# A change to a kernel

A Trainium2 kernel in raw Bass. Each change is traced through the code before it is run; then its result is given, and at the end why.

## The inputs

From the reference program:

~~~python
D_MODEL = 1024
BATCH = 1
SEQ = 128
DEPTH = 2
DEC_BATCH = 1
DEC_SEQ = 512
PAST_LEN = 128
GRID_W = 64
N_MIXERS = 2
N_DA = (DEPTH + 1) // 2
N_ML = DEPTH // 2
DA_HEADS = 8
DA_DK = 64
DA_DV = 2 * DA_DK
DA_QK = DA_HEADS * 2 * DA_DK
DA_V = DA_HEADS * DA_DV
ML_HEADS = 4
ML_DK = D_MODEL // 2 // ML_HEADS
ML_DV = D_MODEL // ML_HEADS
ML_QK = ML_HEADS * ML_DK
ML_V = ML_HEADS * ML_DV
ML_GATES = 2 * 2 * ML_HEADS
ML_IN = 2 * ML_QK + 2 * ML_V + ML_GATES
ML_CHUNK = 64
CONV_W = 3
D_FF = 2816
Q_BLOCK = 128
ROPE_THETA = 10000.0
ALPHA = (2 * DEPTH) ** 0.25
BETA = (8 * DEPTH) ** -0.25
EPS = 1e-5
kernel_name = 'hybrid_diffattn_mlstm_dit_step'
~~~

The reference program's inputs, by name, type and shape:

~~~text
x_prompt: float32 [1, 128, 1024]
x_sample: float32 [1, 512, 1024]
c: float32 [1, 1024]
cache_k: float32 [1, 1, 128, 8, 2, 64]
cache_v: float32 [1, 1, 128, 8, 128]
state_C: float32 [1, 1, 2, 4, 128, 256]
state_n: float32 [1, 1, 2, 4, 128]
state_m: float32 [1, 1, 2, 4]
c_ctx: float32 [1024]
ada_w: float32 [2, 1024, 6144]
ada_b: float32 [2, 6144]
ln_g: float32 [2, 2, 1024]
ln_b: float32 [2, 2, 1024]
da_w_qkv: float32 [1, 1024, 3072]
da_lam: float32 [1, 4, 64]
da_subln: float32 [1, 128]
da_w_o: float32 [1, 1024, 1024]
ml_w_in: float32 [1, 1024, 3088]
ml_conv_w: float32 [1, 3, 1024]
ml_conv_b: float32 [1, 1024]
ml_b_gate: float32 [1, 16]
ml_norm_w: float32 [1, 4, 256]
ml_w_out: float32 [1, 1024, 1024]
ffn_w_up: float32 [2, 1024, 5632]
ffn_conv_w: float32 [2, 3, 5632]
ffn_conv_b: float32 [2, 5632]
ffn_w_down: float32 [2, 2816, 1024]
~~~

## The kernel

This version passes the check below. Parts that the changes do not touch are left out, as marked.

~~~python
import math
from contextlib import ExitStack
import numpy as np
import concourse.bass as bass
from concourse import mybir
F32 = mybir.dt.float32
F32R = mybir.dt.float32r
ALU = mybir.AluOpType
ACT = mybir.ActivationFunctionType
AX = mybir.AxisListType
P = 128
D = 1024
KT = D // P
# ... lines 14 to 16 left out
TP = 644
HALF = TP // 2
# ... lines 19 to 28 left out
QSCALE = DK ** -0.5
KSCALE = MDK ** -0.5
NMOD = 6 * KT
NB = 10
NF = DEPTH * NMOD // 4 - NB
AS = 11
FS = 4
ROWS = 98
V_ADAB = 0
V_LNG = V_ADAB + DEPTH * NMOD
V_LNB = V_LNG + DEPTH * 2 * KT
V_FCW = V_LNB + DEPTH * 2 * KT
V_FCB = V_FCW + DEPTH * 2 * 3 * 2 * GH
V_MCW = V_FCB + DEPTH * 2 * 2 * GH
V_MCB = V_MCW + 3 * KT
V_SUB = V_MCB + KT
V_MNW = V_SUB + 1
V_N0 = V_MNW + KT
V_M0 = V_N0 + 2 * ML_HEADS
V_BG = V_M0 + 2 * ML_HEADS
V_LAM = V_BG + 16
V_COND = V_LAM + 4 * DK
NV = V_COND + 2 * KT
U_QKV = 0
U_WO = U_QKV + 3 * DA_HEADS
U_FFN0 = U_WO + KT
U_MLIN = U_FFN0 + 2 * (2 * GH + KT)
U_MLOUT = U_MLIN + 6 * ML_HEADS
U_FFN1 = U_MLOUT + KT
U_END = U_FFN1 + 2 * (2 * GH + KT)
# ... lines 59 to 64 stand in the diff
def _turn_uses():
    order = [("q", 0), ("k", 0)]
    for h in range(DA_HEADS):
        if h:
            order.append(("t", 5 * h - 1))
        if h < DA_HEADS - 1:
            order.append(("q", h + 1))
        order += [("v", h), ("t", 5 * h), ("t", 5 * h + 1), ("t", 5 * h + 2)]
        if h < DA_HEADS - 1:
            order.append(("k", h + 1))
        order.append(("t", 5 * h + 3))
        if h:
            order.append(("r", h - 1))
    order += [("t", 5 * DA_HEADS - 1), ("r", DA_HEADS - 1)]
    return {u: n for n, u in enumerate(order)}
USE = _turn_uses()
QT = (4, 0, 1, 2, 3)
GROWS = 100
GR = 36
G_MAX, G_E0, G_MIN, G_WS = 0, 5, 10, 15
def _ml_uses():
    order = [("a", 0), ("a", 1), ("g", 0)]
    for h in range(ML_HEADS):
        if h:
            order += [("a", 2 * h + 1), ("t", 5 * h - 1)]
        order += [("k", h), ("t", 5 * h)]
        if h:
            order.append(("c", h - 1))
        order.append(("t", 5 * h + 1))
        if h:
# ... lines 95 to 99 left out
    return {u: n for n, u in enumerate(order)}
# ... lines 101 to 106 left out
ML_ORDER = [at for _, at in sorted((_ml_unit(what, h), 6 * h + c) for h in range(ML_HEADS)
                                   for c, what in enumerate(("q", "k", "v0", "v1", "o0", "o1")))]
GCOL = ((0, 4), (32, 12), (64, 0), (96, 8))
def hybrid_step(nc, a, o):
    ctx = ExitStack()
    with ctx:
# ... lines 113 to 116 left out
        def sem(name):
            return ctx.enter_context(nc.semaphore(name))
        X = sb("X", [P, KT, TP])
# ... lines 120 to 136 left out
        sx = sb("sx", [P, TP + 2])
        ss = sb("ss", [P, TP])
        rs = sb("rs", [P, 2, HALF])
# ... lines 140 to 181 left out
        with ExitStack() as s:
# ... lines 183 to 217 left out
            hOt = [hO[:, k, :] for k in range(2)]
            gr = [O32m[0:GR, k, :] for k in range(6)]
        pj = [ps(f"pj{k}", [P, 2, 512]) for k in range(1)]
        with ExitStack() as s:
            pj.append(ps("pj1", [P, 2, 512], s))
            st_mu = ps("st_mu", [P, 2, 512], s)
            st_va = ps("st_va", [P, 2, 512], s)
        with ExitStack() as s:
            pspare = ps("pspare", [P, 2, 512], s)
            pmod = ps("pmod", [P, 4 * NB, 2], s)
            pspare1 = ps("pspare1", [P, 512], s)
            prow = [ps(f"prow{k}", [ROWS, 512], s) for k in range(2)]
        with ExitStack() as s:
            pspare2 = ps("pspare2", [P, 2, 512], s)
            pfrow = ps("pfrow", [ROWS, 512], s)
            pfmod = ps("pfmod", [P, 4 * NF, 2], s)
        with ExitStack() as s:
            psS = ps("psS", [P, 3 * 512], s)
            psT = ps("psT", [P, 2, 512], s)
            psO = ps("psO", [P, 512], s)
        with ExitStack() as s:
            mS = ps("mS", [P, 2, 512], s)
            mT = ps("mT", [P, 2, 512], s)
            mO = ps("mO", [P, 2, 512], s)
        vec_in, const_in, perm_in, rope_in, ckv_in = (
            sem(n) for n in ("vec_in", "const_in", "perm_in", "rope_in", "ckv_in"))
        w_landed = [sem(f"w_landed{k}") for k in range(2)]
        w_hi, w_lo = sem("w_hi"), sem("w_lo")
        tile_done = sem("tile_done")
        pj_copied = sem("pj_copied")
        pj_added = sem("pj_added")
        aw_landed = [sem(f"aw_landed{k}") for k in range(AS)]
        xin = [sem(f"xin{j}") for j in range(KT)]
# ... lines 251 to 256 stand in the diff
        cond_ready, rows_clear, ones_ready = sem("cond_ready"), sem("rows_clear"), sem("ones_ready")
        h32_ready, h_hi, h_ready = sem("h32_ready"), sem("h_hi"), sem("h_ready")
        o_ready, x_ready = sem("o_ready"), sem("x_ready")
        sx_ready, mu_done, musq_ready, sq_ready, ss_ready, va_done, var_ready, rstd_ready, rstd_psum, xn_ready = (
            sem(n) for n in ("sx_ready", "mu_done", "musq_ready", "sq_ready", "ss_ready", "va_done", "var_ready", "rstd_ready",
                             "rstd_psum", "xn_ready"))
        conv_ready, silu_ready, prod_ready, g_hi, g_ready = (
            sem(n) for n in ("conv_ready", "silu_ready", "prod_ready", "g_hi", "g_ready"))
        out_done, y_ready = sem("out_done"), sem("y_ready")
        lam_prod, lam_exp = sem("lam_prod"), sem("lam_exp")
        sc_done, nmax_ready, exp_ready, att_ready = (sem(n) for n in ("sc_done", "nmax_ready", "exp_ready", "att_ready"))
        t_full, t_free = sem("t_full"), sem("t_free")
        at_hi = sem("at_hi")
        roped, qk_hi, qk_ready, v_hi = (sem(n) for n in ("roped", "qk_hi", "qk_ready", "v_hi"))
        kv_out = [sem("k_out"), sem("v_out")]
        ck_split, sc_part = sem("ck_split"), sem("sc_part")
        ckc_hi = sem("ckc_hi")
        o_full, o_free, osq_ready, onorm, rms_ready = (
            sem(n) for n in ("o_full", "o_free", "osq_ready", "onorm", "rms_ready"))
        (wg_in, wg_clear, tri_in, wgh_ready, wg_ready, g_done, g_copied, ax_ready, ln_ready, lf_ready, a_ready, gm_ready, gx_ready,
         gq_ready, ab_ready, mt_full, mt_free, ms_done, ma_ready, mk_ready, me_ready, mat_hi, mo_full, mo_free,
         msq_ready, mrstd, mconv, msilu, mq_hi, ml_split, mc_hi, c0_in, c0_split, mv_full, mv_hi, mv_lo, c_out, mout_done, sig_ready) = (
            sem(n) for n in (
                "wg_in", "wg_clear", "tri_in", "wgh_ready", "wg_ready", "g_done", "g_copied", "ax_ready", "ln_ready", "lf_ready", "a_ready",
                "gm_ready", "gx_ready", "gq_ready", "ab_ready", "mt_full", "mt_free", "ms_done", "ma_ready", "mk_ready",
                "me_ready", "mat_hi", "mo_full", "mo_free", "msq_ready", "mrstd", "mconv", "msilu", "mq_hi",
                "ml_split", "mc_hi", "c0_in", "c0_split", "mv_full", "mv_hi", "mv_lo", "c_out", "mout_done", "sig_ready"))
        block = ctx.enter_context(nc.Block())
        def U(v):
# ... lines 286 to 290 left out
        def _(sp):
            sp.dma_start(vec[:, :], a["vecs"]).then_inc(vec_in, 16)
            sp.dma_start(ident[:, :], a["mats"][:, 0]).then_inc(const_in, 16)
            def load(src, pair, k, width, first=False):
                if not first:
                    sp.wait_ge(w_lo, 2 * pair + k - 1)
                sp.dma_start(wraw[k][:, 0:width], src).then_inc(w_landed[k], 16)
            def load_ada(units):
                for u in units:
                    if u >= AS:
                        sp.wait_ge(aw_used, u - AS + 1)
                    sp.dma_start(awr[u % AS][:, :, :].rearrange("p a n -> p (a n)"), a["w_ada"][u]).then_inc(aw_landed[u % AS], 16)
            def load_block(n, first=False):
                for k in range(FS):
                    if not first:
                        sp.wait_ge(fw_used, 4 * n + k - 3)
                    sp.dma_start(fwr[k][:, :, :].rearrange("p a n -> p (a n)"), a["w_ada"][bass.ds(4 * NB + 4 * n + k, 1)].rearrange(
# ... lines 308 to 310 left out
            def load_run(w, base, n, width, at=0):
                def body(i):
                    load_pair(w, base, i, width, at)
                loop(sp, n // 2, body)
# ... lines 315 to 321 left out
            for j in range(KT):
                sp.dma_start(X[:, j, :], a["xT"][:, j]).then_inc(xin[j], 16)
            load_ada(range(16, 27))
            sp.dma_start(perm[:, :], a["mats"][:, 1]).then_inc(perm_in, 16)
            sp.dma_start(rope[:, :, :], a["rope"]).then_inc(rope_in, 16)
# ... lines 327 to 330 left out
            load_qkv(4)
            load_ada(range(39, 4 * NB))
            load_qkv(5)
            load_run(a["w_qkv"], 6, 3 * DA_HEADS - 6, D, at=6)
            load_run(a["w_wo"], U_WO, KT, D)
            def load_ffn(layer, base):
                for half in range(2):
                    b = base + half * (2 * GH + KT)
                    at = (2 * layer + half) * 2 * GH
                    if layer:
                        load_run(a["w_up"], b, 2 * GH, D, at=at)
                    else:
                        for i in range(3):
                            load_pair(a["w_up"], b, i, D, at)
                        if half == 0:
                            sp.wait_ge(tile_done, b + 3)
                        load_block(7 * half, first=half == 0)
                        with sp.Fori(3, 9) as i:
                            load_pair(a["w_up"], b, i, D, at)
                            load_block(i + (7 * half - 2))
                        for i in range(9, GH):
                            load_pair(a["w_up"], b, i, D, at)
                    load_run(a["w_dn"], b + 2 * GH, KT, WMAX, at=(2 * layer + half) * KT)
            load_ffn(0, U_FFN0)
            sp.dma_start(wgf[:, :, :], a["w_gate"]).then_inc(wg_in, 16)
            sp.dma_start(trm[:, :, :], a["mats"][:, 4:6]).then_inc(tri_in, 16)
            for v, at in enumerate(ML_ORDER):
                load(a["w_mlin"][at], (U_MLIN + v) // 2, v % 2, D)
            load_run(a["w_mlout"], U_MLOUT, KT, D)
            load_ffn(1, U_FFN1)
# ... lines 361 to 368 stand in the diff
                sp.wait_ge(kv_out[w], 16 * DA_HEADS)
            sp.wait_ge(c_out, 32 * ML_HEADS)
        @block.gpsimd
        def _(pool):
            nc.gpsimd.memset(ones[:, :], 1.0)
            nc.gpsimd.memset(mean_w[:, :], 1.0 / D).then_inc(ones_ready, 1)
            def split_run(base, n, width):
                def body(i):
                    for k in range(2):
                        pool.wait_ge(w_hi, base + 2 * i + k + 1)
                        nc.gpsimd.tensor_tensor(wlo[k][:, 0:width], wraw[k][:, 0:width],
                                                whi[k][:, 0:width].bitcast(F32), ALU.subtract).then_inc(w_lo, 1)
                loop(pool, n // 2, body)
            def split_ffn(base, n, first):
                b = base + 2 * GH + KT
                for j in range(KT):
                    if j == 0:
                        pool.wait_ge(w_hi, base + first + 1)
                        nc.gpsimd.tensor_tensor(wnl[:, :], wraw[0][:, 0:D], wnh[:, :].bitcast(F32), ALU.subtract).then_inc(w_lo, 1)
                    else:
                        split_one(base + first + j, D)
                    residual(j)
                split_run(base + first + KT, 2 * GH - first - KT, D)
                split_run(base + 2 * GH, KT, WMAX)
                split_run(b, 2 * GH, D)
                out_split(b + 2 * GH, n, WMAX, 0)
            def output_lo(src, h_inst):
                def body(j):
                    pool.wait_ge(h_hi, KT * h_inst + j + 1)
                    lo, x, hi = (t[:, bass.ds(j, 1), :].rearrange("p a t -> p (a t)") for t in (Hl, src, Hh))
                    nc.gpsimd.tensor_tensor(lo, x, hi.bitcast(F32), ALU.subtract).then_inc(o_ready, 1)
                loop(pool, KT, body)
            def out_split(base, n, width, first):
                for i in range(first, KT):
                    k = i % 2
                    pool.wait_ge(w_hi, base + i + 1)
                    nc.gpsimd.tensor_tensor(wlo[k][:, 0:width], wraw[k][:, 0:width],
                                            whi[k][:, 0:width].bitcast(F32), ALU.subtract).then_inc(w_lo, 1)
# ... lines 407 to 419 left out
            def h_lo(inst):
                for j in range(KT):
                    pool.wait_ge(h_hi, KT * inst + j + 1)
                    nc.gpsimd.tensor_tensor(Hl[:, j, :], h32[j % 2][:, :], Hh[:, j, :].bitcast(F32), ALU.subtract).then_inc(h_ready, 1)
            def residual(j):
                nc.gpsimd.tensor_scalar(X[:, j, :], X[:, j, :], xa[:, j:j + 1], xb[:, j:j + 1], ALU.mult,
                                        ALU.add).then_inc(x_ready, 1)
            def split_one(v, width):
                pool.wait_ge(w_hi, v + 1)
                nc.gpsimd.tensor_tensor(wlo[v % 2][:, 0:width], wraw[v % 2][:, 0:width],
                                        whi[v % 2][:, 0:width].bitcast(F32), ALU.subtract).then_inc(w_lo, 1)
            split_one(0, D)
            split_one(1, D)
            for j in range(KT):
                pool.wait_ge(h_hi, j + 1)
                nc.gpsimd.tensor_scalar(X[:, j, :], X[:, j, :], ALPHA, None, ALU.mult).then_inc(x_scaled, 1)
            split_run(U_QKV + 2, 3 * DA_HEADS, D)
            output_lo(O32, 1)
            out_split(U_WO, 0, D, 2)
            split_run(U_FFN0, 2, D)
            h_lo(2)
            split_ffn(U_FFN0, 1, 2)
            split_run(U_MLIN, 2, D)
            h_lo(3)
            for j in range(KT):
                split_one(U_MLIN + 2 + j, D)
                residual(j)
            split_run(U_MLIN + 2 + KT, 6 * ML_HEADS - KT, D)
            output_lo(O32m, 4)
            out_split(U_MLOUT, 2, D, 2)
# ... lines 450 to 455 stand in the diff
            def tile(pair, k, ks, n_k=KT, src=None, pairs=1, read=None, spare=None):
                v = 2 * pair + k
                hi, lo = src or (Hh, Hl)
                out = pj[k if pairs == 2 else 0]
                if ks[0] == 0:
                    pe.wait_ge(w_lo, v + 1)
                    if read is None and (not isinstance(v, int) or v > 0):
                        read = (pj_copied, v)
                    if read:
                        pe.wait_ge(*read)
                for j in ks:
                    wh, wl = (w[:, j * P:(j + 1) * P] for w in spare or (whi[k], wlo[k]))
                    for n, (w, x) in enumerate(((wh, hi), (wh, lo), (wl, hi))):
                        for c in range(2):
                            last = mm(out[:, c, 0:HALF], w, x[:, j, c * HALF:(c + 1) * HALF],
                                      start=(j == 0 and n == 0), stop=(j == n_k - 1 and n == 2))
                if ks[-1] == n_k - 1:
                    last.then_inc(tile_done, 1)
            FULL = range(KT)
            def first_pair(pair, n_k, ready, base, src=None, reads=((), ())):
                for j in range(n_k):
                    pe.wait_ge(ready, base + j + 1)
                    for k in range(2):
                        tile(pair, k, [j], n_k, src, pairs=2, read=reads[k])
            def ada_block(n):
                if n > 1:
                    pe.wait_ge(row_copied, n - 1)
                for kp in range(4):
                    u = 4 * n + kp
                    pe.wait_ge(aw_landed[u % AS], 16 * (u // AS + 1))
# ... lines 486 to 507 left out
            def layer_norm_stats(n):
# ... lines 509 to 511 left out
                for c in range(2):
                    mm(st_mu[:, c, 0:HALF], mean_w[:, :], sx[:, c * HALF:(c + 1) * HALF], start=True, stop=False)
                pe.wait_ge(ss_ready, ADDS * (n + 1))
                for c in range(2):
                    mm(st_va[:, c, 0:HALF], mean_w[:, :], ss[:, c * HALF:(c + 1) * HALF], start=True, stop=False)
                pe.wait_ge(pj_added, 2 + KT * (RUNS[n] + 1))
                for c in range(2):
                    last = mm(st_mu[:, c, 0:HALF], mean_w[:, :], X[:, LAST, c * HALF:(c + 1) * HALF], start=False, stop=True)
                last.then_inc(mu_done, 1)
                pe.wait_ge(sq_ready, KT * (n + 1))
                for c in range(2):
                    last = mm(st_va[:, c, 0:HALF], mean_w[:, :], sqj[LAST % 2][:, c * HALF:(c + 1) * HALF], start=False, stop=True)
# ... lines 524 to 576 left out
            def scores(h, st):
# ... lines 578 to 589 left out
                for at, k0, k1, m in spans:
# ... lines 591 to 593 left out
                    for n, (q, kk) in enumerate(((Qh, Kh), (Qh, Kl), (Ql, Kh))):
# ... lines 595 to 615 left out
            def values_ctx(h):
# ... lines 617 to 620 left out
                for n, (v_, t_) in enumerate(((Vh, Aph), (Vh, Apl), (Vl, Aph))):
                    last = mm(psO[:, 0:CTX], v_[par][:, 5, :], t_[:, :], start=(n == 0), stop=(n == 2))
                last.then_inc(o_full, 1)
            def values_lat(h):
# ... lines 625 to 627 left out
                for c in range(5):
                    for n, (v_, t_) in enumerate(((Vh, Ah), (Vh, Al), (Vl, Ah))):
# ... lines 630 to 632 left out
            def rms(h):
                pe.wait_ge(osq_ready, h + 1)
                t_wait(USE["r", h])
                for c in range(2):
                    last = mm(psT[:, c, 0:HALF], ones[:, :], ss[:, c * HALF:(c + 1) * HALF], start=True, stop=True)
# ... lines 638 to 752 left out
            def gates(j):
                for n, (x, w) in enumerate(((Hh, wgh), (Hl, wgh), (Hh, wgl))):
                    for c in range(2):
                        last = mm(mS[0:GROWS, c, 0:HALF], w[:, j, :], x[:, j, c * HALF:(c + 1) * HALF],
# ... lines 757 to 765 left out
            def gate_tables():
                pe.wait_ge(gx_ready, 1)
                m_wait(("g", 0))
                for q, t in enumerate((3, 4, 5)):
# ... lines 770 to 774 left out
            def m_scores(h, st):
# ... lines 776 to 782 left out
                for bank, (k0, k1) in enumerate(spans):
                    for n, (q, kk) in enumerate(((mQh, mKh), (mQh, mKl), (mQl, mKh))):
# ... lines 785 to 792 left out
            def m_turn_v(h, w):
# ... lines 794 to 798 left out
                v = (h32 if h else hOt)[w]
# ... lines 800 to 806 left out
            def m_values(h, part):
# ... lines 808 to 814 left out
                for w in range(2):
# ... lines 816 to 821 left out
                    for c, (vh, vl, th, tl) in enumerate(terms):
                        for n, (v_, t_) in enumerate(((vh, th), (vh, tl), (vl, th))):
# ... lines 824 to 832 left out
            def m_mean(h):
                pe.wait_ge(mo_free, 3 * h + 3)
                m_wait(("c", h))
                for c in range(2):
                    for w in range(2):
                        last = mm(mT[:, c, 0:HALF], ones[:, :], hO[:, w, c * HALF:(c + 1) * HALF], start=(w == 0), stop=(w == 1))
                last.then_inc(mt_full, 1)
            def m_square_sum(h):
                pe.wait_ge(msq_ready, h + 1)
                m_wait(("s", h))
                for c in range(2):
                    for w, sq in enumerate((ss[:, c * HALF:(c + 1) * HALF], rs[:, c, :])):
                        last = mm(mT[:, c, 0:HALF], ones[:, :], sq, start=(w == 0), stop=(w == 1))
                last.then_inc(mt_full, 1)
            def m_head(h):
# ... lines 848 to 854 left out
                if prev:
                    unit("v0", h, range(0, 5))
                    rows(h, 1)
                    unit("v0", h, range(5, 8))
# ... lines 859 to 871 left out
                else:
                    unit("v0", h, FULL)
# ... lines 874 to 936 left out
        def _(act):
            fn = nc.scalar.activation
            def split(pair, k, width=D, guard=True):
# ... lines 940 to 942 left out
                nc.scalar.copy(whi[k][:, 0:width], wraw[k][:, 0:width]).then_inc(w_hi, 1)
            def evac(pair, k, dst, pairs=1):
                act.wait_ge(tile_done, 2 * pair + k + 1)
                nc.scalar.copy(dst.rearrange("p (a b) -> p a b", a=2), pj[k if pairs == 2 else 0][:, :, 0:HALF]
                               ).then_inc(pj_copied, 1)
            def h_build(inst, n):
                for j in range(KT):
                    act.wait_ge(xn_ready, KT * n + j + 1)
                    if j >= 2:
                        act.wait_ge(h_ready, KT * (n + 1) + j - 1)
                    for t0, t1, m in SPANS:
                        fn(h32[j % 2][:, t0:t1], X[:, j, t0:t1], ACT.Identity, scale=la[:, j, m:m + 1], bias=lb[:, j, m:m + 1])
                    act.drain()
                    nc.scalar.copy(Hh[:, j, :], h32[j % 2][:, :]).then_inc(h_hi, 1)
            def square(n, j):
# ... lines 958 to 960 left out
                fn(sqj[j % 2][:, :], X[:, j, :], ACT.Square).then_inc(sq_ready, 1)
            def layer_norm(n):
                nc.scalar.preload_act_table_set("natural_log_exp_and_others")
                act.wait_ge(mu_done, n + 1)
                fn(rs[:, :, :], st_mu[:, :, 0:HALF], ACT.Square).then_inc(musq_ready, 1)
                act.wait_ge(var_ready, n + 1)
                fn(rs[:, :, :].rearrange("p a b -> p (a b)"), sx[:, 0:TP], ACT.Ln)
                act.drain()
                fn(rs[:, :, :], rs[:, :, :], ACT.Exp, scale=-0.5).then_inc(rstd_ready, 1)
                act.drain()
                nc.scalar.copy(st_va[:, :, 0:HALF], rs[:, :, :]).then_inc(rstd_psum, 1)
# ... lines 972 to 986 left out
            def ffn(layer, base, last=False):
                for half in range(2):
                    b = base + half * (2 * GH + KT)
                    cnt = (2 * layer + half) * GH
                    def body(i, width=D):
                        if half == 0 and isinstance(i, int) and i == 0:
                            act.wait_ge(w_landed[0], 16 * (b // 2 + 2))
                            nc.scalar.copy(wnh[:, :], wraw[0][:, 0:D]).then_inc(w_hi, 1)
# ... lines 995 to 1005 left out
                        nc.scalar.copy(g, fpr[:, :]).then_inc(g_hi, 1)
# ... lines 1007 to 1017 left out
            def build(j):
# ... lines 1019 to 1021 left out
                for t0, t1, m in SPANS:
                    fn(h32[j % 2][:, t0:t1], X[:, j, t0:t1], ACT.Identity, scale=la[:, j, m:m + 1], bias=lb[:, j, m:m + 1])
                act.drain()
                nc.scalar.copy(Hh[:, j, :], h32[j % 2][:, :]).then_inc(h_hi, 1)
# ... lines 1026 to 1043 left out
            def turned(h, st):
                act.wait_ge(t_full, USE["t", 5 * h + st] + 1)
                if st == 0:
                    nc.scalar.copy(Aph[:, :], psT[:, 0, 0:CTX]).then_inc(at_hi, 1)
                else:
                    i = QT[st]
                    nc.scalar.copy(Ah[:, :, i * P:(i + 1) * P], psT[:, :, :].rearrange("p a b -> p (a b)")[:, 0:5 * P].rearrange(
# ... lines 1051 to 1067 left out
            def q_hi(n):
                act.wait_ge(roped, 2 * n + 1)
                nc.scalar.copy(Qh[n % 2][:, :], h32[0][:, :]).then_inc(qk_hi, 1)
            def cache_hi(n):
                act.wait_ge(ckv_in, 32 * (n + 1))
                nc.scalar.copy(Kh[n % 2][:, L0 + LAT:KW], ckv[:, 0, :])
                nc.scalar.copy(Vh[n % 2][:, 4, :], ckv[:, 1, :]).then_inc(ckc_hi, 1)
            def k_hi(n):
                act.wait_ge(roped, 2 * n + 2)
                nc.scalar.copy(Kh[n % 2][:, 0:L0 + LAT], h32[1][:, 0:L0 + LAT]).then_inc(qk_hi, 1)
            def values_hi(h):
                act.wait_ge(t_full, USE["v", h] + 1)
                t = psT[:, :, :].rearrange("p a b -> p (a b)")[:, 0:5 * P].rearrange("p (c q) -> p c q", c=5)
                nc.scalar.copy(Vh[h % 2][:, 0:4, :], t[:, 0:4, :])
                nc.scalar.copy(Vh[h % 2][:, 5, :], t[:, 4, :]).then_inc(v_hi, 1)
            def output_hi(src, done, tiles, per=1):
                for j in tiles:
                    act.wait_ge(done, j // per + 1)
                    nc.scalar.copy(Hh[:, j, :], src[:, j, :]).then_inc(h_hi, 1)
            def o_out(h, span, w):
                act.wait_ge(o_full, 2 * h + w + 1)
                nc.scalar.copy(O32[:, h, span[0]:span[1]], psO[:, 0:span[1] - span[0]]).then_inc(o_free, 1)
# ... lines 1090 to 1092 left out
            def rms(h):
                act.wait_ge(t_full, USE["r", h] + 1)
                fn(rs[:, :, :], psT[:, :, 0:HALF], ACT.Ln, scale=1.0 / P, bias=EPS).then_inc(t_free, 1)
                act.drain()
                fn(rs[:, :, :], rs[:, :, :], ACT.Exp, scale=-0.5).then_inc(rms_ready, 1)
# ... lines 1098 to 1169 left out
            for r, c in GCOL:
                last = nc.scalar.copy(wgh[:, :, r:r + 4], wgf[:, :, c:c + 4])
# ... lines 1172 to 1175 left out
            fn(gr[0], mS[0:GR, :, 0:HALF], ACT.Identity, bias=gbias[0:GR, :])
            fn(gr[1], mS[64:64 + GR, :, 0:HALF], ACT.Identity, bias=gbias[64:64 + GR, :]).then_inc(g_copied, 1)
# ... lines 1178 to 1180 left out
            def mevac(what, h, dst):
                v = U_MLIN + _ml_unit(what, h)
                evac(v // 2, v % 2, dst)
                v += 2
                split(v // 2, v % 2)
# ... lines 1186 to 1201 left out
            def m_ab(h, d):
                act.wait_ge(mt_full, MUSE["a", 2 * h + d] + 1)
                nc.scalar.copy(ab[:, d, :], flat[:, d * P:d * P + 3 * P]).then_inc(ab_ready, 1)
            def m_turned(h, st):
                i = QT[st]
                act.wait_ge(mt_full, MUSE["t", 5 * h + st] + 1)
                if i == 4:
                    nc.scalar.copy(mAph[:, :], flat[:, 0:P]).then_inc(mat_hi, 1)
                else:
                    c = (i % 2) * P
                    nc.scalar.copy(mAh[:, :, c:c + P], flat[:, 0:6 * P].rearrange("p (c q) -> p c q", c=6)).then_inc(mat_hi, 1)
            def m_out(h, part):
# ... lines 1214 to 1217 left out
                nc.scalar.copy(hO[:, :, at:at + w], mO[:, :, 0:w]).then_inc(mo_free, 1)
# ... lines 1219 to 1221 left out
            def m_q_hi(h):
# ... lines 1223 to 1225 left out
                nc.scalar.copy(mQh[:, :], h32[0][:, :]).then_inc(mq_hi, 1)
            def m_k_hi(h):
                n0 = vec[:, V_N0:V_N0 + 2 * ML_HEADS].rearrange("p (d h) -> p d h", d=2)[:, :, h]
                act.wait_ge(msilu, 2 * h + 2)
                nc.scalar.copy(mKh[:, 0:TP - 2], h32[1][:, 0:TP - 2])
                nc.scalar.copy(mKh[:, TP - 2 + P:TP + P], n0).then_inc(mq_hi, 1)
            def m_v_hi(h, w):
                act.wait_ge(mv_full, 2 * h + w + 1)
                t = mO[:, :, :].rearrange("p a b -> p (a b)")[:, 0:5 * P].rearrange("p (c q) -> p c q", c=5)
                nc.scalar.copy(vc[:, w * P:(w + 1) * P], t[:, 4, :])
                nc.scalar.copy(mVh[:, :, w * P:(w + 1) * P], t).then_inc(mv_hi, 1)
            def m_load_c(h):
                act.dma_start(c0[:, :, :], a["state_C"][:, h]).then_inc(c0_in, 16)
            def m_c_hi(h):
                act.wait_ge(c0_in, 16 * (h + 1))
                nc.scalar.copy(mCh[:, :, :], c0[:, :, :]).then_inc(mc_hi, 1)
            def m_states(h):
                act.wait_ge(mt_full, MUSE["n", h] + 1)
                act.wait_ge(c0_split, h + 1)
                nc.scalar.copy(nst[:, :, h:h + 1], mT[:, :, MDV:MDV + 1])
                nc.scalar.copy(cst[:, :, :], mT[:, :, 0:MDV]).then_inc(mt_free, 1)
                act.drain()
                for d in range(2):
                    act.dma_start(o["state_C"][4 * d + h], cst[:, d, :]).then_inc(c_out, 16)
            def m_squares(h):
                act.wait_ge(mt_free, MUSE["c", h] + 1)
                fn(ss[:, :], hO[:, 0, :], ACT.Square)
                fn(rs[:, :, :].rearrange("p a b -> p (a b)"), hO[:, 1, :], ACT.Square).then_inc(msq_ready, 1)
            def m_rstd(h):
                act.wait_ge(mt_full, MUSE["s", h] + 1)
                fn(rs[:, :, :], mT[:, :, 0:HALF], ACT.Ln, scale=1.0 / MDV, bias=EPS).then_inc(mt_free, 1)
                act.drain()
                fn(rs[:, :, :], rs[:, :, :], ACT.Exp, scale=-0.5).then_inc(mrstd, 1)
            def m_sigmoid(t):
                act.drain()
                fn(t, t, ACT.Sigmoid).then_inc(sig_ready, 1)
                table()
            def m_head(h):
                prev, last = h > 0, h + 1 == ML_HEADS
                def early(w):
                    if last:
                        mevac(f"o{w}", h, h32[w][:, :])
                    else:
                        act.wait_ge(mconv, 2 * h + 2 + w)
# ... lines 1270 to 1278 stand in the diff
                    act.wait_ge(mt_full, MUSE["k", h] + 1)
                    mevac("v1", h, h32[1][:, :])
                    m_out(h - 1, 2)
                    m_c_hi(h)
                    m_turned(h, 0)
                    m_exps(h, 2)
                    m_v_hi(h, 0)
                    m_squares(h - 1)
                    early(0)
                    m_v_hi(h, 1)
                    m_turned(h, 1)
# ... lines 1290 to 1296 stand in the diff
                    m_v_hi(h, 0)
                    m_exps(h, 0)
                    m_v_hi(h, 1)
                    m_exps(h, 1)
                    m_turned(h, 0)
                    m_c_hi(h)
                    m_exps(h, 2)
                    early(0)
                    m_turned(h, 1)
                m_exps(h, 3)
                m_states(h)
                early(1)
                m_turned(h, 2)
                m_out(h, 0)
                if last:
                    act.wait_ge(tile_done, U_MLOUT)
                    output_hi(O32m, mout_done, range(0, 2), per=2)
                    m_exps(h, 4)
                    output_hi(O32m, mout_done, range(2, 4), per=2)
                    m_out(h, 1)
                    output_hi(O32m, mout_done, range(4, 6), per=2)
                    m_turned(h, 3)
                    m_turned(h, 4)
                    m_sigmoid(h32t[:, :, :])
                    m_out(h, 2)
                    m_squares(h)
                    m_rstd(h)
                else:
                    m_exps(h, 4)
                    m_silu(h + 1, 0)
                    m_silu(h + 1, 1)
                    table()
                    m_out(h, 1)
                    mevac("o0", h, sig[:, 0, :])
                    m_q_hi(h + 1)
                    m_turned(h, 3)
                    m_k_hi(h + 1)
                    act.wait_ge(c_out, 32 * (h + 1))
                    m_load_c(h + 1)
                    mevac("o1", h, sig[:, 1, :])
            def gate_exps():
                act.wait_ge(gm_ready, 1)
                m0 = gm0[0:GR, :]
                fn(gr[4][:, L0:TP], gr[3][:, L0:TP], ACT.Exp, scale=-1.0, bias=m0)
                fn(gr[4][:, 0:L0], gr[3][:, 0:L0], ACT.Exp, scale=-1.0)
                fn(gr[5], gr[5], ACT.Exp, scale=-1.0)
                fn(gr[1][:, C0:C0 + CTX], Ar[0:GR, C0:C0 + CTX], ACT.Exp, bias=gnb[0:GR, :]).then_inc(gx_ready, 1)
            mevac("q", 0, sx[:, 1:TP + 1])
            act.wait_ge(ax_ready, 1)
            fn(gr[2], gr[2], ACT.Exp, scale=-1.0)
            act.drain()
            fn(gr[2], gr[2], ACT.Ln, bias=1.0).then_inc(ln_ready, 1)
            m_load_c(0)
            act.wait_ge(mconv, 1)
            mevac("k", 0, sx[:, 1:TP + 1])
            m_silu(0, 0)
            m_q_hi(0)
# ... lines 1354 to 1359 stand in the diff
            output_hi(O32m, mout_done, range(6, 8), per=2)
            act.wait_ge(c_out, 32 * ML_HEADS)
            acc_tiles(U_MLOUT, 2, D, D)
            layer_norm(2)
# ... lines 1364 to 1371 stand in the diff
            tt, ts, stt = nc.vector.tensor_tensor, nc.vector.tensor_scalar, nc.vector.scalar_tensor_tensor
            def col(i, n=1):
                return vec[:, bass.ds(i, n)] if not isinstance(i, int) else vec[:, i:i + n]
            def add_bias(pm, t0, t1, base=0):
                b = vec[:, V_ADAB + t0:V_ADAB + t1]
                last = tt(mods[:, t0:t1, :], pm[:, t0 - base:t1 - base, :], b[:, :, None].to_broadcast([P, t1 - t0, 2]), ALU.add)
                if t1 == 4 * NB:
                    last.then_inc(mods_ready, 1)
                dve.drain()
            def copy_rows(n):
                dve.wait_ge(aw_used, 4 * (n + 1))
                if n > 1:
                    dve.wait_ge(row_turned, n - 1)
                nc.vector.tensor_copy(arow[n % 2][:, :], prow[n % 2][:, :]).then_inc(row_copied, 1)
            def copy_block(n):
                dve.wait_ge(fw_used, 4 * n + 4)
                nc.vector.tensor_copy(frow[:, :], pfrow[:, :]).then_inc(frow_copied, 1)
            def build_lo(j):
                dve.wait_ge(h_hi, j + 1)
                tt(Hl[:, j, :], h32[j % 2][:, :], Hh[:, j, :].bitcast(F32), ALU.subtract).then_inc(h_ready, 1)
            def mod(layer, which):
                at = layer * NMOD + which * KT
                return mods[:, at:at + KT, :]
            def coefficients(ln, shift=None, scale=None):
                at = (2 * ln[0] + ln[1]) * KT
                g, b = vec[:, V_LNG + at:V_LNG + at + KT], vec[:, V_LNB + at:V_LNB + at + KT]
                if shift is None:
                    ts(xa[:, :], g, 1.0, None, ALU.mult)
                    ts(xb[:, :], b, 1.0, None, ALU.mult)
                    dve.drain()
# ... lines 1402 to 1415 left out
            def gated(base, gate, acc):
                if acc:
                    nc.vector.memset(sx[:, :], 0.0)
                    for k in range(2):
                        clear_pads(h32[k])
                    dve.drain()
                def tile(j, k):
                    dve.wait_ge(tile_done, base + j + 1)
                    for bank, c0, c1, at, m in PIECES:
                        x = X[:, bass.ds(j, 1), at:at + c1 - c0].rearrange("p a t -> p (a t)")
                        gt = mods[:, bass.ds(gate + j, 1), m]
                        last = stt(out=x, in0=pj[k][:, bank, c0:c1], scalar=gt, in1=x, op0=ALU.mult, op1=ALU.add)
                    last.then_inc(pj_added, 1)
                if not acc:
                    def body(i):
                        for k in range(2):
                            tile(2 * i + k, k)
                        dve.drain()
                    loop(dve, KT // 2, body)
                    return
                for j in range(KT):
                    tile(j, j % 2)
                    if j < LAST:
                        dve.drain()
                        tt(sx[:, 0:TP], sx[:, 0:TP], X[:, j, :], ALU.add).then_inc(sx_ready, 1)
                        dve.drain()
            def layer_norm(n):
                dve.wait_ge(va_done, n + 1)
                dve.wait_ge(musq_ready, n + 1)
                sx2 = sx[:, 0:TP].rearrange("p (a b) -> p a b", a=2)
                stt(out=sx2, in0=rs[:, :, :], scalar=-1.0, in1=st_va[:, :, 0:HALF], op0=ALU.mult, op1=ALU.add)
# ... lines 1447 to 1455 stand in the diff
                    tt(x, x, st_mu[:, :, 0:HALF], ALU.subtract).then_inc(xn_ready, 1)
            def ffn(layer, base):
                for k in range(2):
                    nc.vector.memset(fus[k][:, 0:1], 0.0)
                    nc.vector.memset(fus[k][:, TP + 1:TP + 2], 0.0)
                dve.drain()
                for half in range(2):
                    b = base + half * (2 * GH + KT)
                    cnt = (2 * layer + half) * GH
                    w0 = V_FCW + (2 * layer + half) * 3 * 2 * GH
                    b0 = V_FCB + (2 * layer + half) * 2 * GH
                    copied = 3 * DA_HEADS + layer * 6 * ML_HEADS + 2 * cnt
                    def body(i):
                        for k in range(2):
                            f, c = fus[k], fcv[k]
                            dve.wait_ge(pj_copied, copied + 2 * i + k + 1)
                            tap = [col(w0 + 2 * GH * t + 2 * i + k) for t in range(3)]
                            ts(c[:, :], f[:, 1:TP + 1], tap[1], col(b0 + 2 * i + k), ALU.mult, ALU.add)
                            dve.drain()
                            stt(out=c[:, :], in0=f[:, 0:TP], scalar=tap[0], in1=c[:, :], op0=ALU.mult, op1=ALU.add)
                            dve.drain()
                            stt(out=c[:, :], in0=f[:, 2:TP + 2], scalar=tap[2], in1=c[:, :], op0=ALU.mult,
                                op1=ALU.add).then_inc(conv_ready, 1)
                        dve.drain()
                        dve.wait_ge(silu_ready, cnt + i + 1)
                        tt(fpr[:, :], fsg[:, :], fcv[1][:, :], ALU.mult).then_inc(prod_ready, 1)
                        dve.drain()
                        dve.wait_ge(g_hi, cnt + i + 1)
                        gh, gl = (g[:, bass.ds(i, 1), :].rearrange("p a t -> p (a t)") for g in (Gh, Gl))
                        tt(gl, fpr[:, :], gh.bitcast(F32), ALU.subtract).then_inc(g_ready, 1)
# ... lines 1486 to 1530 left out
            nc.vector.tensor_reduce(lam[:, 0:2], lamp[:, :, :], AX.X, ALU.add).then_inc(lam_prod, 1)
            ts(lam[:, 6:7], vec[:, V_SUB:V_SUB + 1], 1.0 - LAM_INIT, None, ALU.mult)
            dve.wait_ge(lam_exp, 1)
            stt(out=lam[:, 4:5], in0=lam[:, 3:4], scalar=-LAM_INIT, in1=lam[:, 2:3], op0=ALU.add, op1=ALU.subtract)
            dve.drain()
            def nmax(h, st):
# ... lines 1537 to 1539 left out
                nc.vector.tensor_reduce(sm[:, 0:2], s_, AX.X, ALU.max)
# ... lines 1541 to 1554 left out
            def turned(h, st):
                dve.wait_ge(at_hi, 5 * h + st + 1)
                if st == 0:
                    tt(Apl[:, :], psT[:, 0, 0:CTX], Aph[:, :].bitcast(F32), ALU.subtract).then_inc(t_free, 1)
                else:
                    i = QT[st]
                    t = psT[:, :, :].rearrange("p a b -> p (a b)")[:, 0:5 * P].rearrange("p (c q) -> p c q", c=5)
                    tt(Al[:, :, i * P:(i + 1) * P], t, Ah[:, :, i * P:(i + 1) * P].bitcast(F32), ALU.subtract).then_inc(t_free, 1)
            def rotate(which, n):
                src = h32[0] if which == "q" else h32[1]
                dve.wait_ge(t_full, USE[which, n] + 1)
                tt(sx[:, 0:LAT], psT[:, 0, :], rope[:, 1, :], ALU.mult).then_inc(t_free, 1)
# ... lines 1567 to 1569 left out
                tt(x, x, sx[:, 0:LAT], ALU.add).then_inc(roped, 1)
                dve.drain()
            def q_lo(n):
                dve.wait_ge(qk_hi, 2 * n + 1)
                tt(Ql[n % 2][:, :], h32[0][:, :], Qh[n % 2][:, :].bitcast(F32), ALU.subtract).then_inc(qk_ready, 1)
            def k_lo(n):
                par = n % 2
                dve.wait_ge(ckc_hi, n + 1)
                tt(Kl[par][:, L0 + LAT:KW], ckv[:, 0, :], Kh[par][:, L0 + LAT:KW].bitcast(F32), ALU.subtract)
                tt(Vl[par][:, 4, :], ckv[:, 1, :], Vh[par][:, 4, :].bitcast(F32), ALU.subtract).then_inc(ck_split, 1)
                dve.wait_ge(qk_hi, 2 * n + 2)
                tt(Kl[par][:, 0:L0 + LAT], h32[1][:, 0:L0 + LAT], Kh[par][:, 0:L0 + LAT].bitcast(F32),
                   ALU.subtract).then_inc(qk_ready, 1)
            def values_lo(n):
# ... lines 1584 to 1586 left out
                tt(Vl[par][:, 0:4, :], t[:, 0:4, :], Vh[par][:, 0:4, :].bitcast(F32), ALU.subtract)
                tt(Vl[par][:, 5, :], t[:, 4, :], Vh[par][:, 5, :].bitcast(F32), ALU.subtract).then_inc(t_free, 1)
            def normalise(h):
                dve.wait_ge(rms_ready, h + 1)
                stt(out=O32[:, h, :], in0=O32[:, h, :], scalar=lam[:, 6:7], in1=rs[:, :, :].rearrange("p a b -> p (a b)"),
# ... lines 1592 to 1667 left out
            for r, c in GCOL:
                last = tt(wgl[:, :, r:r + 4], wgf[:, :, c:c + 4], wgh[:, :, r:r + 4].bitcast(F32), ALU.subtract)
# ... lines 1670 to 1674 left out
            nc.vector.memset(sx[:, 0:1], 0.0)
            nc.vector.memset(sx[:, TP + 1:TP + 2], 0.0)
# ... lines 1677 to 1683 left out
            def gate_rows():
# ... lines 1685 to 1688 left out
                stt(out=gr[0], in0=gr[0], scalar=0.0, in1=gr[2], op0=ALU.min, op1=ALU.subtract)
# ... lines 1690 to 1701 left out
                tt(Ar[0:GR, :], gr[1], b, ALU.subtract).then_inc(a_ready, 1)
# ... lines 1703 to 1771 left out
            def m_turned(h, st):
                i = QT[st]
                dve.wait_ge(mat_hi, 5 * h + st + 1)
                if i == 4:
                    tt(mApl[:, :], flat[:, 0:P], mAph[:, :].bitcast(F32), ALU.subtract).then_inc(mt_free, 1)
                else:
                    c = (i % 2) * P
                    tt(mAl[:, :, c:c + P], flat[:, 0:6 * P].rearrange("p (c q) -> p c q", c=6),
                       mAh[:, :, c:c + P].bitcast(F32), ALU.subtract).then_inc(mt_free, 1)
            def m_conv(h, w):
# ... lines 1782 to 1788 left out
                ts(c[:, :], sx[:, 1:TP + 1], tap[1], col(V_MCB + 4 * w + h), ALU.mult, ALU.add)
                dve.drain()
                stt(out=c[:, :], in0=sx[:, 0:TP], scalar=tap[0], in1=c[:, :], op0=ALU.mult, op1=ALU.add)
                dve.drain()
                stt(out=c[:, :], in0=sx[:, 2:TP + 2], scalar=tap[2], in1=c[:, :], op0=ALU.mult,
                    op1=ALU.add).then_inc(mconv, 1)
            def m_q_lo(h):
                dve.wait_ge(mq_hi, 2 * h + 1)
                tt(mQl[:, :], h32[0][:, :], mQh[:, :].bitcast(F32), ALU.subtract)
            def m_k_lo(h):
                n0 = vec[:, V_N0:V_N0 + 2 * ML_HEADS].rearrange("p (d h) -> p d h", d=2)[:, :, h]
                dve.wait_ge(mq_hi, 2 * h + 2)
                tt(mKl[:, TP - 2 + P:TP + P], n0, mKh[:, TP - 2 + P:TP + P].bitcast(F32), ALU.subtract)
                tt(mKl[:, 0:TP - 2], h32[1][:, 0:TP - 2], mKh[:, 0:TP - 2].bitcast(F32), ALU.subtract).then_inc(mk_ready, 1)
            def m_v_lo(h, w):
                dve.wait_ge(mv_hi, 2 * h + w + 1)
                t = mO[:, :, :].rearrange("p a b -> p (a b)")[:, 0:5 * P].rearrange("p (c q) -> p c q", c=5)
                tt(mVl[:, :, w * P:(w + 1) * P], t, mVh[:, :, w * P:(w + 1) * P].bitcast(F32), ALU.subtract).then_inc(mv_lo, 1)
            def m_c_lo(h):
                dve.wait_ge(mc_hi, h + 1)
                tt(mCl[:, :, :], c0[:, :, :], mCh[:, :, :].bitcast(F32), ALU.subtract).then_inc(c0_split, 1)
# ... lines 1810 to 1814 left out
            def m_centre(h):
                dve.wait_ge(mt_full, MUSE["c", h] + 1)
                for w in range(2):
                    x = hO[:, w, :].rearrange("p (a b) -> p a b", a=2)
                    last = stt(out=x, in0=mT[:, :, 0:HALF], scalar=-1.0 / MDV, in1=x, op0=ALU.mult, op1=ALU.add)
                last.then_inc(mt_free, 1)
            def m_final(h):
# ... lines 1822 to 1824 left out
                for w in range(2):
                    stt(out=hO[:, w, :], in0=hO[:, w, :], scalar=col(V_MNW + 2 * h + w), in1=rs[:, :, :].rearrange("p a b -> p (a b)"),
# ... lines 1827 to 1962 left out
~~~

## The check

Each version is built for the chip and then run in the instruction-level simulator with its race detector on. The run must end, and the outputs must be finite and agree with the reference within bounds. A version can fail by a data race, a semaphore race, a deadlock, NaN or inf, wrong values, a read of memory that it has not written, or a refusal by the build. The simulator fills memory that was never written with NaN and refuses most reads of bytes that still belong to an earlier tile.

## Change 1, to the kernel above

~~~diff
--- before.py
+++ after.py
@@ -59,6 +59,8 @@
 MCOP = 3 * DA_HEADS + 4 * GH
 RUNS = (0, 2, 3, 5)
 LAST = KT - 1
+ORDER = (0, 1, 5, 2, 3, 6, 4, 7)
+SIDE = (5, 6, 7)
 ADDS = LAST - 1
 PIECES = ((0, 0, L0 - 1, 0, 0), (0, L0 - 1, HALF, L0 - 1, 1), (1, 0, HALF, HALF, 1))
 SPANS = ((C0, C0 + CTX, 0), (L0, L0 + LAT, 1))
@@ -251,6 +253,7 @@
         fw_landed = [sem(f"fw_landed{k}") for k in range(FS)]
         fw_used, frow_copied, frow_turned = sem("fw_used"), sem("frow_copied"), sem("frow_turned")
         mods_ready = sem("mods_ready")
+        mur_ready, mur_copied, side_ready = sem("mur_ready"), sem("mur_copied"), sem("side_ready")
         coef_ready, x_scaled = sem("coef_ready"), sem("x_scaled")
         aw_used = sem("aw_used")
         row_copied, row_turned = sem("row_copied"), sem("row_turned")
@@ -361,8 +364,8 @@
             sp.dma_start(o["state_n"], nst[:, :, :].rearrange("p d h -> p (d h)")).then_inc(out_done, 16)
             for d in range(2):
                 sp.dma_start(o["state_m"][4 * d:4 * d + 4].rearrange("(a c) -> a c", c=1), mst[32 * d:32 * d + 4, :]).then_inc(out_done, 16)
-            for j in range(KT):
-                sp.wait_ge(y_ready, j + 1)
+            for n, j in enumerate(ORDER):
+                sp.wait_ge(y_ready, n + 1)
                 sp.dma_start(o["yT"][:, j], X[:, j, :]).then_inc(out_done, 16)
             sp.wait_ge(out_done, 16 * (KT + 3))
             for w in range(2):
@@ -450,6 +453,14 @@
             split_run(U_FFN1, 2, D)
             h_lo(5)
             split_ffn(U_FFN1, 3, 2)
+            pool.wait_ge(rstd_ready, 4)
+            for j in SIDE:
+                x = X[:, j, :]
+                nc.gpsimd.tensor_tensor(x, x, rs[:, :, :].rearrange("p a b -> p (a b)"), ALU.mult)
+                pool.drain()
+                if j == SIDE[0]:
+                    pool.wait_ge(mur_copied, 1)
+                nc.gpsimd.tensor_tensor(x, x, sx[:, 0:TP], ALU.subtract).then_inc(side_ready, 1)
         @block.tensor
         def _(pe):
             mm = nc.tensor.matmul
@@ -1270,9 +1281,9 @@
                         mevac("qk"[w], h + 1, sx[:, 1:TP + 1])
                 if prev:
                     m_ab(h, 0)
+                    m_ab(h, 1)
                     act.wait_ge(mk_ready, h + 1)
                     mevac("v0", h, h32[0][:, :])
-                    m_ab(h, 1)
                     m_exps(h, 0)
                     m_turned(h - 1, 4)
                     m_exps(h, 1)
@@ -1290,7 +1301,6 @@
                     m_sigmoid(sig[:, :, :])
                     m_rstd(h - 1)
                 else:
-                    mevac("v0", h, hOt[0])
                     m_ab(h, 0)
                     m_ab(h, 1)
                     mevac("v1", h, hOt[1])
@@ -1354,6 +1364,7 @@
             m_silu(0, 1)
             table()
             m_k_hi(0)
+            mevac("v0", 0, hOt[0])
             gate_exps()
             for h in range(ML_HEADS):
                 m_head(h)
@@ -1364,8 +1375,13 @@
             h_build(5, 2)
             ffn(1, U_FFN1, last=True)
             layer_norm(3)
-            for j in range(KT):
-                act.wait_ge(xn_ready, KT * 3 + j + 1)
+            act.wait_ge(mur_ready, 1)
+            nc.scalar.copy(sx[:, 0:TP].rearrange("p (a b) -> p a b", a=2), st_mu[:, :, 0:HALF]).then_inc(mur_copied, 1)
+            for j in ORDER:
+                if j in SIDE:
+                    act.wait_ge(side_ready, j - SIDE[0] + 1)
+                else:
+                    act.wait_ge(xn_ready, KT * 3 + j + 1)
                 fn(X[:, j, :], X[:, j, :], ACT.Identity, scale=xa[:, j:j + 1], bias=xb[:, j:j + 1]).then_inc(y_ready, 1)
         @block.vector
         def _(dve):
@@ -1447,9 +1463,11 @@
                 dve.drain()
                 ts(sx[:, 0:TP], sx[:, 0:TP], 0.0, EPS, ALU.max, ALU.add).then_inc(var_ready, 1)
                 dve.wait_ge(rstd_ready, n + 1)
-                tt(st_mu[:, :, 0:HALF], st_mu[:, :, 0:HALF], rs[:, :, :], ALU.mult)
+                mur = tt(st_mu[:, :, 0:HALF], st_mu[:, :, 0:HALF], rs[:, :, :], ALU.mult)
+                if n == 3:
+                    mur.then_inc(mur_ready, 1)
                 dve.wait_ge(rstd_psum, n + 1)
-                for j in range(KT):
+                for j in range(KT if n < 3 else SIDE[0]):
                     x = X[:, j, :].rearrange("p (a b) -> p a b", a=2)
                     tt(x, x, st_va[:, :, 0:HALF], ALU.mult)
                     dve.drain()
~~~

### Trace

1. The hunks in order.
   - Constants: `ORDER = (0, 1, 5, 2, 3, 6, 4, 7)` and `SIDE = (5, 6, 7)`.
   - Three semaphores: `mur_ready`, `mur_copied`, `side_ready`.
   - SP: stores of X to `yT` follow `ORDER`, the n-th waiting `y_ready >= n+1`.
   - Pool: a tail on X tiles 5, 6, 7 that reads `rs` and `sx`.
   - ACT `m_head`, heads 1 to 3: `m_ab(h, 1)` goes ahead of the `mk_ready` wait and the v0 evacuation.
   - ACT, head 0: `mevac("v0", 0, hOt[0])` goes ahead of `gate_exps()`.
   - ACT tail: copies `st_mu` (PSUM) into `sx`, then applies the output affine in `ORDER`.
   - DVE `layer_norm`: `mur_ready` is raised when n is 3, and that loop shrinks to j = 0..4.

2. Does the store order match the affines? ACT runs tiles 0, 1, 5, 2, 3, 6, 4, 7, each raising `y_ready` by 1, and ACT is strict FIFO. SP's third store waits for 3 and stores tile 5, which is ACT's third. The last waits for 8 and stores tile 7. `ORDER` names each tile once, so `out_done` still gains 8 store increments and `16 * (KT + 3)` is unchanged.

3. Counts on the side path. Pool raises `side_ready` to 1, 2, 3 for tiles 5, 6, 7. ACT waits for `j - SIDE[0] + 1`: 1, 2, 3 in that order. For DVE tiles ACT waits `xn_ready` at 25, 26, 28 position by value: tiles 0 and 1 need 25 and 26, then 27, 28 and finally 29 for tile 4. DVE raises five increments from 24, ending at 29. The old wait for up to 32 is gone from the ACT tail. The counts meet.

4. May Pool overwrite X tiles 5 to 7 once `rstd_ready >= 4`? Each layer_norm raises that once, and DVE's wait `rstd_ready, n + 1` confirms 4 for n = 3. Behind it lie `var_ready`, then DVE's waits on `va_done` and `musq_ready`. PE's last statistics matmul follows `pj_added` and `sq_ready`, so DVE's gated writes and ACT's squares of X have completed. PE's own read of X is tile 7 for the mean, ended by `mu_done`, which ACT waited for. DVE now leaves tiles 5 to 7 alone. The overwrite is ordered.

5. What does Pool read in `rs`? The Exp writes it and carries the `rstd_ready` increment, so the value has landed. ACT's later copy into `st_va` only reads it, and nothing printed after it writes `rs`. Shapes: 2 x 322 = 644 flattened against X's 644. All operands are SBUF fp32, legal for Pool, which cannot reach PSUM; that is why the mean goes through `sx`.

6. Is `sx` free when ACT writes it? Its earlier users are PE's mean matmul (ended by `mu_done`), DVE's variance chain (ended by `var_ready`), and ACT's own Ln, followed by `act.drain()`. DVE does not touch `sx` after `var_ready`. The new write waits `mur_ready >= 1`, attached to the DVE multiply that writes mean times rstd, so the data is the product. Pool waits `mur_copied` before its first subtraction; later ones follow on the same queue. The bytes written are columns 0 to 643, the same as read.

7. Pool multiplies and subtracts the same tile in place, with `pool.drain()` between. Each core also reads only its own partitions, so no cross-core stale read arises. The arithmetic is x times rstd minus mean times rstd, as on DVE.

8. Can the tail cycle? DVE raises `mur_ready` before waiting for `rstd_psum`. ACT issues the `rstd_psum` copy before waiting for `mur_ready`. Pool needs only ACT. No cycle.

9. PSUM banks: ACT's copy reads `st_mu` while DVE, released by `rstd_psum`, goes to `st_va` for j = 0, drains, then reads `st_mu`. The PSUM page of the Trainium skill says that two engines reading one bank and quadrant at the same time collide, reads included. No semaphore orders the ACT read against DVE's first `st_mu` read. By the skill's cycle figures ACT takes about (172 + 644)/1.2 = 680 ns. DVE's preceding multiply takes about (120 + 644)/0.96 = 796 ns plus a drain, and starts on the completion of the copy that ACT issues just ahead. ACT therefore normally finishes first. It is a margin by time, not by a wait; no bytes are written by either read, so no byte-level race exists.

10. Head 0: could ACT's wait for tile v0 before `gate_exps` lock against PE's `pe.wait_ge(gx_ready, 1)` in `gate_tables`? Turn order is a0, a1, g0. `gate_tables` also does `m_wait(("g", 0))`, which by its place needs a0 and a1 freed. Those need `m_ab(0, 0)` and `m_ab(0, 1)`, which formerly followed the v0 evacuation on ACT. So in the passing order PE's v0 unit already preceded `gate_tables`. Whether `rows(0, 0)` sits before v0 and needs `gate_exps` is in omitted lines; the printed `a_ready` for `Ar` comes before the exps.

11. `hOt[0]` is `hO`, while the gate rows are `O32m`, so the early v0 does not overwrite `gr` by name. The evacuation sequence q, k, v0, v1 keeps `pj_copied` in order. Its `split` of unit v+2 also keeps its sequence.

12. Heads 1 to 3: PE issues v0 for 0..5, `rows(h, 1)`, then 5..8. The `mt_full` for a(2h+1) therefore comes before v0's `tile_done`, and waiting for it first cannot lock. `rows(h, 1)` needs the preceding turn freed, which `m_ab(h, 0)` starts. Overwriting `ab[:, 1, :]` earlier loses the `mk_ready` wait as cover, yet the `mt_full` wait in `m_ab(h, 1)` stays. The reads of `ab` are in omitted lines. The `h32[0]` evacuation still follows `mk_ready`.

13. Weighing: counts, data orders and engine rules close. The riskiest new access is ACT's read of `st_mu`: its data is closed by `act.wait_ge(mur_ready, 1)`, while the shared bank with DVE's reads rests on timing alone. The hidden PE row order is the second doubt. The forecast is a pass, with a bank conflict as the main alternative.

Verdict before the run: it passes the check (chance of passing: 70 in 100).

### Result

The version failed with a data race.

~~~text
PsumBankConflict: PSUM bank conflict (core 0): DVE READ(st_mu) and the earlier Activation READ(st_mu) both use PSUM bank 4, partitions 0-31, and nothing orders them: the earlier instruction is Activation instruction #1007 and engine DVE is only synchronized with Activation instructions through #1006.
Prior Instruction I-11386 : ACT TensorCopy wait:S[mur_ready]>=1 out=[dt.float32@sx_set:[[646, 128], [1, 644]]] in=[dt.float32@st_mu_set:[[1024, 128], [512, 2], [1, 322]]]  update:S[mur_copied]++1
Current Instruction I-14222 : DVE TensorTensor out=[dt.float32@X_set:[[5152, 128], [1, 644]]] in=[dt.float32@X_set:[[5152, 128], [1, 644]], dt.float32@st_mu_set:[[1024, 128], [512, 2], [1, 322]]] op=AluOpType.subtract  update:S[xn_ready]++1
~~~

## Trying a fix

Step 9 found this. ACT #1007 is the `mur_copied` copy of `st_mu`; DVE's `xn_ready` subtract reads the same bank 4 and knows ACT only through #1006. Its `rstd_psum` wait ends before that copy. For n = 3 DVE must also wait for `mur_copied`.

~~~diff
--- before.py
+++ after.py
@@ -1468,4 +1468,6 @@
                     mur.then_inc(mur_ready, 1)
                 dve.wait_ge(rstd_psum, n + 1)
+                if n == 3:
+                    dve.wait_ge(mur_copied, 1)
                 for j in range(KT if n < 3 else SIDE[0]):
                     x = X[:, j, :].rearrange("p (a b) -> p a b", a=2)
~~~

The increment sits on the ACT copy itself, so every later DVE read of `st_mu`, in both banks, follows it. ACT waits only for `mur_ready`, which DVE raises before the new wait, so no cycle forms. `mur_copied` is raised once and both waiters only compare it. What remains is a fault that the stop at this point hid, in the Pool tail or the final affines; their orders closed in the trace, so a pass is likely. Chance of passing: 93 in 100.

The patched version passed the check.

The pass confirms that the conflict was the only fault the check finds in this change; the patched version was not run on a chip. The patch cures it and keeps the whole change. It gives up the overlap of ACT's copy with DVE's first multiply by `st_va`, which touches no byte of `st_mu`. The wait could stand just before the first subtraction of `st_mu` instead.

## Why change 1 failed

The PSUM page of the Trainium skill counts two engines' reads of one bank and quadrant at the same time as a collision, so a semaphore has to order them. In the starting kernel, ACT's printed read of `st_mu` raises `musq_ready`, for which DVE waits before going on. On a chip, overlapping reads raise `PSUM_COLLISION` and mostly return wrong data. No run on a chip shows whether these two would overlap, so harm is possible and not shown.

The trace in hindsight. Step 9 found the place and the rule: "No semaphore orders the ACT read against DVE's first `st_mu` read." It then excused the pair by estimated durations and by "no byte-level race exists". Durations order nothing, and the check reports an unordered PSUM bank conflict as a data race even when both accesses are reads. Listing the waits that DVE passes before the subtraction would have settled the failure.

Step 13 rightly said that the data of the riskiest access is closed by `act.wait_ge(mur_ready, 1)`. That wait orders ACT after DVE's write, and says nothing of DVE's later reads. The step admitted that the shared bank "rests on timing alone" and still forecast a pass; that weighing is the error. Its "engine rules close" is false for the same reason, since the rule on PSUM banks was left open. Its second doubt, the hidden PE row order, did not show as a fault when the patched version ran to the end.

Step 9's "ACT therefore normally finishes first" is unsupported as well: no figure there bounds when ACT starts its copy. In step 3, "25, 26, 28 position by value" is garbled: by `KT * 3 + j + 1`, tiles 0 to 4 wait for 25, 26, 27, 28, 29.

To carry over. When a change adds an engine's read of a PSUM bank, find the semaphore waits that order it against each access, earlier or later, of every other engine to that bank and quadrant, reads included, and never accept a time margin in its place.
